# A change to a kernel

A Trainium2 kernel in raw Bass. Each change is traced through the code before it is run; then its result is given, and at the end why.

## The inputs

From the reference program:

~~~python
D_MODEL = 1024
BATCH = 1
SEQ = 1024
DEPTH = 1
DEC_BATCH = 8
DEC_SEQ = 8
PAST_LEN = 4096
PAGE_SIZE = 128
N_HEADS = 8
HEAD_DIM = 64
N_KV_HEADS = 2
GROUP = N_HEADS // N_KV_HEADS
ATTN_DIM = N_HEADS * HEAD_DIM
KV_DIM = N_KV_HEADS * HEAD_DIM
N_IDX_HEADS = 4
IDX_DIM = 64
TOPK_MAX = 256
CONV_DIM = D_MODEL - ATTN_DIM
CONV_WIDTH = 3
MIX_DIM = ATTN_DIM + CONV_DIM
D_FF = 2816
PLE_DIM = 256
ROPE_THETA = 10000.0
RMS_EPS = 1e-6
Q_BLOCK = 128
_SPLITS = (ATTN_DIM, KV_DIM, KV_DIM, N_IDX_HEADS * IDX_DIM, IDX_DIM, N_IDX_HEADS, CONV_DIM, CONV_DIM, CONV_DIM)
PROJ_DIM = ATTN_DIM + 2 * KV_DIM + N_IDX_HEADS * IDX_DIM + IDX_DIM + N_IDX_HEADS + 3 * CONV_DIM
kernel_name = 'hybrid_dsa_shortconv_macaron_step'
_drawn_inputs = setup_inputs
def setup_inputs(seed: int = 0) -> dict:
    key = jax.random.key(seed)
    ks = jax.random.split(key, 32)
    f32 = jnp.float32
    n_pages = PAST_LEN // PAGE_SIZE
    n_pool = (DEC_BATCH * n_pages * 5) // 4
    def nrm(k, shape, scale):
        return jax.random.normal(k, shape, f32) * scale
    def gain(k, shape):
        return 1.0 + 0.05 * jax.random.normal(k, shape, f32)
    page_table = jax.random.permutation(ks[0], n_pool)[:DEC_BATCH * n_pages].reshape(DEC_BATCH, n_pages).astype(jnp.int32)
    return {
        'x_prompt': nrm(ks[1], (BATCH, SEQ, D_MODEL), 1.0),
        'x_sample': nrm(ks[2], (DEC_BATCH, DEC_SEQ, D_MODEL), 1.0),
        'cache_k': nrm(ks[3], (DEPTH, n_pool, PAGE_SIZE, N_KV_HEADS, HEAD_DIM), 1.0),
        'cache_v': nrm(ks[4], (DEPTH, n_pool, PAGE_SIZE, N_KV_HEADS, HEAD_DIM), 1.0),
        'cache_idx_k': nrm(ks[5], (DEPTH, n_pool, PAGE_SIZE, IDX_DIM), 1.0),
        'state_conv': nrm(ks[6], (DEPTH, DEC_BATCH, CONV_WIDTH - 1, CONV_DIM), 1.0),
        'page_table': page_table,
        'p_prompt': nrm(ks[7], (DEPTH, BATCH, SEQ, PLE_DIM), 1.0),
        'p_sample': nrm(ks[8], (DEPTH, DEC_BATCH, DEC_SEQ, PLE_DIM), 1.0),
        'g_ffn1': gain(ks[9], (DEPTH, D_MODEL)),
        'w1_gate': nrm(ks[10], (DEPTH, D_MODEL, D_FF), D_MODEL ** -0.5),
        'w1_up': nrm(ks[11], (DEPTH, D_MODEL, D_FF), D_MODEL ** -0.5),
        'w1_down': nrm(ks[12], (DEPTH, D_FF, D_MODEL), D_FF ** -0.5),
        'g_mix': gain(ks[13], (DEPTH, D_MODEL)),
        'w_in': nrm(ks[14], (DEPTH, D_MODEL, PROJ_DIM), D_MODEL ** -0.5),
        'conv_w': nrm(ks[15], (DEPTH, CONV_WIDTH, CONV_DIM), CONV_WIDTH ** -0.5),
        'w_out': nrm(ks[16], (DEPTH, MIX_DIM, D_MODEL), MIX_DIM ** -0.5),
        'g_ffn2': gain(ks[17], (DEPTH, D_MODEL)),
        'w2_gate': nrm(ks[18], (DEPTH, D_MODEL, D_FF), D_MODEL ** -0.5),
        'w2_up': nrm(ks[19], (DEPTH, D_MODEL, D_FF), D_MODEL ** -0.5),
        'w2_down': nrm(ks[20], (DEPTH, D_FF, D_MODEL), D_FF ** -0.5),
        'g_ple': gain(ks[21], (DEPTH, D_MODEL)),
        'w_ple_gate': nrm(ks[22], (DEPTH, D_MODEL, D_MODEL), D_MODEL ** -0.5),
        'w_ple_proj': nrm(ks[23], (DEPTH, PLE_DIM, D_MODEL), PLE_DIM ** -0.5),
        'g_final': gain(ks[24], (D_MODEL,)),
    }
def setup_inputs(seed=0):
    import zlib
    import numpy as np
    out = dict(_drawn_inputs(seed))
    spreads = {}
    factors = {'g_ffn2': 3.735, 'g_ple': 7.362}
    for name, (base, spread) in spreads.items():
        noise = np.random.default_rng([zlib.crc32(name.encode()), seed]).standard_normal(out[name].shape)
        drawn = base * np.exp(spread * noise) if base else spread * noise
        out[name] = __import__('jax').numpy.asarray(drawn.astype(out[name].dtype))
    for name, factor in factors.items():
        out[name] = (out[name] * factor).astype(out[name].dtype)
    return out
~~~

## The kernel

This version passes the check below. Parts that the changes do not touch are left out, as marked.

~~~python
import numpy as np
import concourse.bass as bass
from concourse import mybir
from contextlib import ExitStack
f32, f32r, bf16, i32 = mybir.dt.float32, mybir.dt.float32r, mybir.dt.bfloat16, mybir.dt.int32
ALU, ACT, AX = mybir.AluOpType, mybir.ActivationFunctionType, mybir.AxisListType
D, FF = 1024, 2816
SEQ, NB, DT = 1024, 8, 8
T = SEQ + NB * DT
KT, FT = D // 128, FF // 128
PAIRS = FT // 2
PAST, PAGE = 4096, 128
PAGES = PAST // PAGE
NPOOL = NB * PAGES * 5 // 4
TOPK = 256
HALF = PAST // 2
HW = HALF + DT
NS = PAST + DT
CH = [(0, 364), (364, 362), (726, 362)]
N_IN, N_OUT, N_PLE = 21, 8, 8
T_K, T_Q, T_V, T_CONV = 3, 4, 8, 9
NEG = -3.0e38
STRUCK = -3.3e38
OFF = -float(2 ** 100)
W_READY = 16 + 1
DVE_LO = {4: 1, 7: 4}
POOL_LO = [kt for kt in range(KT) if kt not in DVE_LO.values()]
# ... lines 28 to 56 left out
def first_norm():
    for c in range(3):
        for m in range(KT):
            yield "down", c, m
        yield "sums", c, 0
        yield "spread", c, 0
        for kt in range(KT):
            yield "scale", c, kt
def program(nc, x_in, consts_in, ident_in, sel_in, wg_in, ptab_in, rope_in, w_gu, w_d, w_ring, w_pp,
            idx_pages, kv_pages, p_in, y_out, k_out, v_out, ik_out, conv_out, x_spill, idx_flat):
    ctx = ExitStack()
    with ctx:
        def at(name, shape, dt, offset):
            return nc.alloc_sbuf_tensor_at(name, shape, dt, offset=16512 + offset)
        def sem(name):
            return ctx.enter_context(nc.semaphore(name))
        ones = at("ones", [128, 128], f32, 0)
        consts = at("consts", [128, 64], f32, 512)
        eps = at("eps", [128, 1], f32, 768)
        zero = at("zero", [128, 1], f32, 800)
        ident = at("ident", [128, 2, 128], f32, 832)
        tri = ident[:, 1, :]
        sel = at("sel", [128, NB, 64], bf16, 1856)
        conv_st = at("conv_st", [128, 4, NB, 2], f32, 2880)
        iw = at("iw", [128, 9, 4], f32, 3136)
        conv_new = at("conv_new", [128, 4, 18], f32, 3296)
        ptab = at("ptab", [1, NB * PAGES], i32, 3584)
        m8 = at("m8", [128, 8], f32, 4608)
        mx = at("mx", [128, 2], f32, 4640)
        nb = at("nb", [128, 2], f32, 4672)
        rs = at("rs", [128, 2], f32, 4704)
        ri = at("ri", [128, 2], f32, 4736)
        mx9 = at("mx9", [64, 2, 9], f32, 4768)
        tau = at("tau", [128, 1], f32, 4864)
        cnt = at("cnt", [128, 8], f32, 4896)
        cstmp = at("cstmp", [128, 2, NB, 2], f32, 4928)
        wgt = at("wgt", [128, 2, 128], f32, 5056)
        x = at("x", [128, KT, T], f32, 6144)
        convf = at("convf", [128, 4, T], f32, 6144)
        tb = [at(f"tb{i}", [128, T], f32, 23552 + 4352 * i) for i in range(4)]
        attn = at("attn", [128, 4, T], f32, 23552)
        xn_hi = at("xn_hi", [128, KT, T], f32r, 40960)
        xn_lo = at("xn_lo", [128, KT, T], f32r, 75776)
        h_hi = at("h_hi", [128, 2, T], f32r, 135168)
        h_lo = at("h_lo", [128, 2, T], f32r, 143872)
        gu_hi = [at(f"gu_hi{s}", [128, 2, KT, 128], f32r, o) for s, o in enumerate((168960, 110592))]
# ... lines 103 to 111 left out
        sq_last = [at(f"sq_last{kt}", [128, T], f32, 152576 + 4352 * kt) for kt in range(KT)]
        sq = [sq_low, sq_high, sq_low, sq_high, sq_last]
        diag = at("diag", [128, 3, 128], f32, 206848)
        ssq = at("ssq", [128, T], f32, 208384)
        rstd = at("rstd", [128, 2, 2, 3], f32, 6080)
        wi_hi = [at(f"wi_hi{s}", [128, KT, 128], f32r, 110592 + 4096 * s) for s in range(2)]
        wi_lo = [at(f"wi_lo{s}", [128, KT, 128], f32r, 118784 + 4096 * s) for s in range(2)]
        wraw = [at(f"wraw{s}", [128, KT, 128], f32, 126976 + 4096 * s) for s in range(2)]
        rope = at("rope", [128, 2, T], f32, 135168)
        qT = at("qT", [128, 4, T], f32, 143872)
        kT = at("kT", [128, T], f32, 161280)
        iqT = at("iqT", [128, 2, T], f32, 165632)
        ikT = at("ikT", [128, T], f32, 174336)
        iwT = at("iwT", [128, T], f32, 187136)
        V = at("V", [128, 8, 128], f32, 178688)
        vT = at("vT", [128, T], f32, 182784)
        scores = at("scores", [128, 4608], f32, 187136)
        rl = at("rl", [128, 2, 512], f32, 205568)
        iqbd = at("iqbd", [128, 4, 64], f32, 209664)
        ikn = at("ikn", [128, 4, DT], f32, 210688)
        Wm = at("Wm", [128, 2, 64], f32, 210816)
        WT = at("WT", [128, 2, 128], f32, 211328)
        kn = at("kn", [128, NB * DT], f32, 212352)
        idxp = [at(f"idxp{s}", [128, 4, 512], f32, 40960 + 8192 * s) for s in range(2)]
        R = [at(f"R{s}", [128, 2, 512], f32, 57344 + 4096 * s) for s in range(2)]
        S0 = at("S0", [128, HW], f32, 65536)
        Wk = at("Wk", [128, HW], f32, 73760)
        eqb = at("eqb", [128, HW], bf16, 81984)
        cum = at("cum", [128, HW], f32, 86112)
        vals = at("vals", [128, TOPK], f32, 94336)
        valsB = at("valsB", [64, TOPK], f32, 95360)
        smask = at("smask", [128, HW], bf16, 96384)
        qbd = at("qbd", [128, NB, 64], f32, 100512)
        vn = at("vn", [DT, NB, 128], f32, 102560)
        Sx = [at("Sx0", [128, 1024], f32, 205568), at("Sx1", [128, 1024], f32, 40960)]
        PT = [at("PT0", [128, 8, 128], f32, 45056), at("PT1", [128, 8, 128], f32, 49152)]
        Sa = [at(f"Sa{s}", [64, NS], f32, 40960 + 16416 * s) for s in range(2)]
# ... lines 149 to 157 left out
        ps = ctx.enter_context(nc.psum_tensor("ps", [128, 8, 512], f32))
        gain = lambda k, kt: consts[:, k * KT + kt:k * KT + kt + 1]
        tap = lambda j, w: consts[:, 40 + 3 * j + w:41 + 3 * j + w]
        causal8 = consts[64:128, 52:60]
        def block_cols(b):
            o = 128 * (b * (b + 1) // 2)
            return scores[:, o:o + 128 * (b + 1)]
        x_loaded = [sem(f"x_loaded{c}") for c in range(3)]
        consts_loaded, sel_loaded, sel_ready, memset_done = sem("consts_loaded"), sem("sel_loaded"), sem("sel_ready"), sem("memset_done")
        sq_done, ssq_done, sums_done, rms_done, recip_done = sem("sq_done"), sem("ssq_done"), sem("sums_done"), sem("rms_done"), sem("recip_done")
        diag_done, spread_done, xnf_done, xn_hi_done = sem("diag_done"), sem("spread_done"), sem("xnf_done"), sem("xn_hi_done")
        xn_pool, xn_dve = sem("xn_pool"), sem("xn_dve")
        F = []
        for f in range(2):
            F.append({n: sem(f"ffn{f}_{n}") for n in (
                "gu_loaded", "d_loaded", "gu_hi_done", "gu_ready", "d_hi_done", "d_ready", "gate_done", "up_done",
                "silu_done", "hmul_done", "h_hi_done", "h_ready", "down_done", "acc_done")})
        idx_gathered, x_spilled, rope_loaded = sem("idx_gathered"), sem("x_spilled"), sem("rope_loaded")
        wi_loaded = [sem(f"wi_loaded{s}") for s in range(2)]
        wi_hi_done, wi_ready, z_done, z_free = sem("wi_hi_done"), sem("wi_ready"), sem("z_done"), sem("z_free")
        iw_out, iw_done, iw_copied = sem("iw_out"), sem("iw_done"), sem("iw_copied")
        rope_step, rope_dve = sem("rope_step"), sem("rope_dve")
        rope_pstep, rope_pool, conv_step, conv_done = sem("rope_pstep"), sem("rope_pool"), sem("conv_step"), sem("conv_done")
        idx_mm, idx_relu, idx_acc = sem("idx_mm"), sem("idx_relu"), sem("idx_acc")
        prep_zero, prep_dve, wt_done, wm_t, wm_ready = sem("prep_zero"), sem("prep_dve"), sem("wt_done"), sem("wm_t"), sem("wm_ready")
        kn_ready, qbd_zero, qbd_ready, s0_pad = sem("kn_ready"), sem("qbd_zero"), sem("qbd_ready"), sem("s0_pad")
        v_t, v_copied = sem("v_t"), sem("v_copied")
        idx_loaded = [sem(f"idx_loaded{s}") for s in range(2)]
        si_mm, si_relu, si_w, si_evac = sem("si_mm"), sem("si_relu"), sem("si_w"), sem("si_evac")
        top_step = sem("top_step")
        qk_done, smax_done, nb_done, exp_done, ri_done, norm_done = sem("qk_done"), sem("smax_done"), sem("nb_done"), sem("exp_done"), sem("ri_done"), sem("norm_done")
        tr_done, pt_done, pv_done, o_done, mask_ready = sem("tr_done"), sem("pt_done"), sem("pv_done"), sem("o_done"), sem("mask_ready")
        stop_step, smask_ready = sem("stop_step"), sem("smask_ready")
        kv_loaded = [sem(f"kv_loaded{s}") for s in range(3)]
        s_mm, s_evac, s_mx, s_nb, s_exp, s_ri, s_norm = sem("s_mm"), sem("s_evac"), sem("s_mx"), sem("s_nb"), sem("s_exp"), sem("s_ri"), sem("s_norm")
        s_tr, s_pt, s_pv, s_o = sem("s_tr"), sem("s_pt"), sem("s_pv"), sem("s_o")
        x_back, mix_hi, mixa_ready, mixc_ready, wo_added = [sem(f"x_back{j}") for j in range(4)], sem("mix_hi"), sem("mixa_ready"), sem("mixc_ready"), sem("wo_added")
        pe_loaded, pe_hi_done, pe_ready = sem("pe_loaded"), sem("pe_hi_done"), sem("pe_ready")
        pp_loaded = [sem(f"pp_loaded{s}") for s in range(2)]
        pp_hi_done, pp_ready = sem("pp_hi_done"), sem("pp_ready")
        pg_done, pj_done, sig_done, pmul_done, ple_done = sem("pg_done"), sem("pj_done"), sem("sig_done"), sem("pmul_done"), sem("ple_done")
        stored = sem("stored")
        y_stored = sem("y_stored")
        def wait(eng, s, v):
            if v > 0:
                eng.wait_ge(s, v)
        def x_final(eng, k, c, m):
            if k == 0:
                eng.wait_ge(x_loaded[c], 16)
            elif k in (1, 3):
                eng.wait_ge(F[k // 2]["acc_done"], 2 + 24 * (PAIRS - 1) + 8 * c + m + 1)
            elif k == 2:
                eng.wait_ge(wo_added, 3 * m + c + 1)
            else:
                eng.wait_ge(ple_done, 3 * m + c + 1)
        def steps_to(k, c, m, tiles):
            return 3 * tiles * k + (3 * m + c + 1 if k in (2, 4) else tiles * c + m + 1)
        def add_square(eng, k, c, m):
            if m == 0:
                return
            o, n = CH[c]
            done = steps_to(k, c, m - 1, KT - 1)
            eng.wait_ge(sq_done, steps_to(k, c, m, KT))
            wait(eng, ssq_done, done - 1)
            eng.tensor_tensor(ssq[:, o:o + n], (sq[k][0] if m == 1 else ssq)[:, o:o + n], sq[k][m][:, o:o + n], ALU.add).then_inc(ssq_done, 1)
        def normed(eng, k, c):
            eng.wait_ge(xn_pool, len(POOL_LO) * (3 * k + c + 1))
            eng.wait_ge(xn_dve, len(DVE_LO) * (3 * k + c + 1))
# ... lines 226 to 233 left out
            def page_numbers(first):
                return nc.values_load_multi_w_load_instructions(ptab[0:1, bass.ds(first, 8)], engines=(mybir.EngineType.SP,),
                                                                min_val=0, max_val=NPOOL - 1)[1]
            def gather(i, j):
                for r, page in enumerate(page_numbers(i * PAGES + j)):
                    sp.dma_start(idx_flat[bass.ds(i, 1), :, bass.ds(j * PAGE + r * PAGE, PAGE)],
                                 idx_pages[bass.ds(page, 1)]).then_inc(idx_gathered, 16)
            def ffn_loads(f, i, beside):
                with sp.Fori(0, 2) as s:
                    sp.wait_ge(F[f]["gu_ready"], i * 2 + s + 1)
                    sp.dma_start(raw_gu[:, :, :, :], w_gu[f][bass.ds(i * 2 + s, 1)].rearrange("o p a k n -> p (o a) k n")).then_inc(F[f]["gu_loaded"], 16)
                    if beside:
                        gather(i, s * 8)
                with sp.Fori(0, 2) as s:
                    sp.wait_ge(F[f]["d_ready"], i * 2 + s + 1)
                    sp.dma_start(raw_d[:, :], w_d[f][bass.ds(i * 2 + s, 1)].rearrange("o p n -> p (o n)")).then_inc(F[f]["d_loaded"], 16)
                    if beside:
                        gather(i, s * 8 + 16)
# ... lines 252 to 256 left out
            def ring_load(w):
                wait(sp, wi_ready, w - 1)
                sp.dma_start(wraw[w % 2][:, :, :], w_ring[w]).then_inc(wi_loaded[w % 2], 16)
# ... lines 260 to 277 left out
            def idx_load(kc):
                wait(sp, si_mm, 2 * (kc - 1))
                sp.dma_start(idxp[kc % 2][:, :, :],
                             idx_flat[:, :, kc * 512:kc * 512 + 512].rearrange("(pr b) d k -> (b d) pr k", b=2)).then_inc(idx_loaded[kc % 2], 16)
            for kc in range(8):
                idx_load(kc)
            def kv_load(b):
                with sp.Fori(0, PAGES // 8) as j:
                    for r, page in enumerate(page_numbers(j * 8 + b * PAGES)):
                        sp.dma_start(kv[b % 3][:, bass.ds(j * 8 + r, 1), :], kv_pages[bass.ds(page, 1)].rearrange("o p n -> p o n")).then_inc(kv_loaded[b % 3], 16)
# ... lines 288 to 327 left out
        def _(pool):
# ... lines 329 to 331 left out
            def norm(k, order):
                for what, c, m in order:
                    o, n = CH[c]
                    if what == "down" and k and m in (2, 4, 6):
                        add_square(nc.gpsimd, k, c, m)
                    elif what == "scale" and m in POOL_LO and k < 4:
                        pool.wait_ge(xn_hi_done, KT * (3 * k + c) + m + 1)
                        nc.gpsimd.tensor_tensor(xn_lo[:, m, o:o + n], sq[k][m][:, o:o + n], xn_hi[:, m, o:o + n].bitcast(f32), ALU.subtract).then_inc(xn_pool, 1)
            def ffn(f):
                s_ = F[f]
                pool.drain().then_inc(s_["gu_ready"], 1)
                pool.drain().then_inc(s_["d_ready"], 1)
                def split_gu(i, s):
                    pool.wait_ge(s_["gu_loaded"], i * 32 + 16 * (s + 1))
                    pool.wait_ge(s_["up_done"], i * 6 + (3 * s + 1))
                    nc.gpsimd.tensor_tensor(gu_hi[s][:, :, :, :], raw_gu[:, :, :, :], zero[:, :].unsqueeze(2).unsqueeze(3).to_broadcast([128, 2, KT, 128]), ALU.add).then_inc(s_["gu_hi_done"], 1)
                    pool.wait_ge(s_["gu_hi_done"], i * 2 + (s + 1))
                    nc.gpsimd.tensor_tensor(gu_lo[s][:, :, :, :], raw_gu[:, :, :, :], gu_hi[s][:, :, :, :].bitcast(f32), ALU.subtract).then_inc(s_["gu_ready"], 1)
                def split_d(i):
                    pool.wait_ge(s_["down_done"], i * 24 + W_READY)
                    for s in range(2):
                        pool.wait_ge(s_["d_loaded"], i * 32 + 16 * (s + 1))
                        nc.gpsimd.tensor_tensor(d_hi[:, s, :], raw_d[:, :], zero[:, :].to_broadcast([128, D]), ALU.add).then_inc(s_["d_hi_done"], 1)
                        pool.wait_ge(s_["d_hi_done"], i * 2 + (s + 1))
                        nc.gpsimd.tensor_tensor(d_lo[:, s, :], raw_d[:, :], d_hi[:, s, :].bitcast(f32), ALU.subtract).then_inc(s_["d_ready"], 1)
# ... lines 357 to 367 left out
            def ring_lo(w):
                pool.wait_ge(wi_hi_done, w + 1)
                nc.gpsimd.tensor_tensor(wi_lo[w % 2][:, :, :], wraw[w % 2][:, :, :], wi_hi[w % 2][:, :, :].bitcast(f32), ALU.subtract).then_inc(wi_ready, 1)
# ... lines 371 to 376 left out
            def step(ins, s, count):
                count[0] += 1
                ins.then_inc(s, 1)
                pool.wait_ge(s, count[0])
            rsteps, csteps = [0], [0]
            g = nc.gpsimd
            for t in range(T_K, N_IN):
                if t in range(T_K, T_V):
# ... lines 385 to 390 left out
                    step(g.tensor_tensor(zs[:, :], zs[:, :], rope[:, 1, :], ALU.mult), rope_pstep, rsteps)
                    g.tensor_tensor(dst, z[:, :], zs[:, :], ALU.add).then_inc(rope_pool, 1)
                    if t == T_K:
                        pool.wait_ge(rope_pool, 1)
                        g.tensor_copy(kn[:, :], kT[:, SEQ:T]).then_inc(kn_ready, 1)
                if t >= T_CONV and (t - T_CONV) % 3 == 2:
# ... lines 397 to 407 left out
                    for lag in (1, 2):
# ... lines 409 to 411 left out
                        st(g.tensor_tensor(us(yb)[:, :, 0:lag], us(yb)[:, :, 0:lag], cstmp[:, lag - 1, :, 2 - lag:2], ALU.add))
                    g.tensor_tensor(convf[:, j, :], yb[:, :], cb[:, :], ALU.mult).then_inc(conv_done, 1)
                if t + 2 < N_IN:
                    ring_lo(t + 2)
# ... lines 416 to 426 left out
            for u in range(64):
                n = 128 * (u // 8 + 1)
                pool.wait_ge(ri_done, u + 1)
                g.tensor_scalar(Sx[u % 2][:, 0:n], Sx[u % 2][:, 0:n], ri[:, u % 2:u % 2 + 1], None, ALU.mult).then_inc(norm_done, 1)
            ring_lo(N_IN)
            for c, (o, n) in enumerate(CH):
# ... lines 433 to 448 left out
        def _(act):
            A = nc.scalar.activation
# ... lines 451 to 453 left out
            def square(k, c, m):
                o, n = CH[c]
                x_final(act, k, c, m)
                A(sq[k][m][:, o:o + n], x[:, m, o:o + n], ACT.Square).then_inc(sq_done, 1)
            def norm(k, order, step_square):
                for what, c, m in order:
                    o, n = CH[c]
                    if what == step_square:
                        square(k, c, KT - 1 if k in (2, 4) else m)
                    elif what == "sums":
                        act.wait_ge(sums_done, 3 * k + c + 1)
                        A(rstd[:, c % 2, 0, :], ps[:, c, 0:3], ACT.Sqrt, bias=eps[:, :], scale=1.0 / D).then_inc(rms_done, 1)
                    elif what == "scale" and k < 4:
                        act.wait_ge(xnf_done, KT * (3 * k + c) + m + 1)
                        A(xn_hi[:, m, o:o + n], sq[k][m][:, o:o + n], ACT.Copy).then_inc(xn_hi_done, 1)
# ... lines 469 to 481 left out
            def ring_hi(w):
                act.wait_ge(wi_loaded[w % 2], 16 * (w // 2 + 1))
                if w in (0, N_IN + N_OUT):
                    act.wait_ge(F[w // N_IN]["up_done"], 4 + 6 * PAIRS)
                elif w < N_IN + N_OUT:
                    wait(act, z_done, 3 * (w - 1))
                else:
                    wait(act, pg_done, 3 * (w - 1 - N_IN - N_OUT))
                A(wi_hi[w % 2][:, :, :], wraw[w % 2][:, :, :], ACT.Copy).then_inc(wi_hi_done, 1)
# ... lines 491 to 534 left out
                evac(t)
                ring_hi(t + 2)
            q = 0
            normed(act, 1, 2)
            for b in range(2, 8):
                for h in range(4):
                    for o in range(0, 128 * (b + 1), 512):
                        n = min(512, 128 * (b + 1) - o)
                        act.wait_ge(idx_mm, q + 1)
                        wait(act, idx_acc, q - 1)
                        A(rl[:, q % 2, 0:n], ps[:, 6 + q % 2, 0:n], ACT.Relu).then_inc(idx_relu, 1)
                        q += 1
            for t in range(3, N_IN):
                evac(t)
                if t + 2 < N_IN:
                    ring_hi(t + 2)
            for i in range(2):
                act.wait_ge(v_t, i + 1)
                A(V[:, 4 * i:4 * i + 4, :].rearrange("p a b -> p (a b)"), ps[:, 6 + i, :], ACT.Copy).then_inc(v_copied, 1)
            for i in range(2):
                act.wait_ge(v_t, 3 + i)
                A(vn[:, 4 * i:4 * i + 4, :].rearrange("p a b -> p (a b)"), ps[0:DT, 6 + i, :], ACT.Copy).then_inc(v_copied, 1)
            for kc in range(9):
                n = 512 if kc < 8 else DT
                for gr in range(2):
                    act.wait_ge(si_mm, 2 * kc + gr + 1)
                    if gr == 0:
                        wait(act, si_w, kc - 1)
                    A(R[kc % 2][:, gr, 0:n], ps[:, 2 * (kc % 2) + gr, 0:n], ACT.Relu).then_inc(si_relu, 1)
                act.wait_ge(si_w, kc + 1)
                half, o = (kc // 4, (kc % 4) * 512) if kc < 8 else (1, HALF)
                A(S0[64 * half:64 * half + 64, o:o + n], ps[64 * half:64 * half + 64, 4 + kc % 2, 0:n], ACT.Copy).then_inc(si_evac, 1)
            G = 0
            def pt_evac(u, G):
                nblk = u // 8 + 1
                for o in range(0, nblk, 4):
                    k = min(4, nblk - o)
                    act.wait_ge(tr_done, G + 1)
                    if o == 0:
                        wait(act, pv_done, u - 1)
                    A(PT[u % 2][:, o:o + k, :].rearrange("p a b -> p (a b)"), ps[:, 4 + G % 2, 0:128 * k], ACT.Copy).then_inc(pt_done, 1)
                    G += 1
                return G
            for u in range(65):
                if u < 64:
                    n = 128 * (u // 8 + 1)
                    act.wait_ge(nb_done, u + 1)
                    A(Sx[u % 2][:, 0:n], Sx[u % 2][:, 0:n], ACT.Exp, bias=nb[:, u % 2:u % 2 + 1], scale=0.125,
                      accum_out=rs[:, u % 2:u % 2 + 1]).then_inc(exp_done, 1)
                if u >= 1:
                    G = pt_evac(u - 1, G)
            for b in range(NB + 1):
                if b < NB:
                    act.wait_ge(s_nb, b + 1)
                    A(Sa[b % 2][:, :], Sa[b % 2][:, :], ACT.Exp, bias=nb[0:64, b % 2:b % 2 + 1], scale=0.125,
                      accum_out=rs[0:64, b % 2:b % 2 + 1]).then_inc(s_exp, 1)
                if b >= 1:
                    a = b - 1
# ... lines 593 to 624 left out
            def ple_hi(m):
                if m:
                    ring_hi(N_IN + N_OUT + m)
                act.wait_ge(pp_loaded[m % 2], 16 * (m // 2 + 1))
                wait(act, pj_done, 3 * (m - 1))
                A(pp_hi[m % 2][:, :, :], pp_raw[m % 2][:, :, :], ACT.Copy).then_inc(pp_hi_done, 1)
# ... lines 631 to 633 left out
            def sigmoid(m, c):
                o, n = CH[c]
                act.wait_ge(pg_done, 3 * m + c + 1)
                wait(act, pmul_done, 3 * (m - 1) + c + 1)
                A(silu[:, c, 0:n], ps[:, c, 0:n], ACT.Sigmoid).then_inc(sig_done, 1)
# ... lines 639 to 650 left out
        def _(dve):
            v = nc.vector
            dve.wait_ge(consts_loaded, 16 * 5)
            def norm(k, order, add):
                for what, c, m in order:
                    o, n = CH[c]
# ... lines 657 to 674 left out
                    elif what == "scale":
                        dve.wait_ge(spread_done, 3 * k + c + 1)
                        out = sq[k][m][:, o:o + n] if k < 4 else y[:, m, o:o + n]
                        v.scalar_tensor_tensor(out=out, in0=x[:, m, o:o + n], scalar=gain(k, m),
                                               in1=ps[:, 3 + c, 0:n], op0=ALU.mult, op1=ALU.mult).then_inc(xnf_done, 1)
                        if k < 4 and m in DVE_LO:
                            kt = DVE_LO[m]
                            dve.wait_ge(xn_hi_done, KT * (3 * k + c) + kt + 1)
                            v.tensor_tensor(xn_lo[:, kt, o:o + n], sq[k][kt][:, o:o + n], xn_hi[:, kt, o:o + n].bitcast(f32), ALU.subtract).then_inc(xn_dve, 1)
            def ffn(f):
                s_ = F[f]
                dve.drain().then_inc(s_["hmul_done"], 3)
                dve.drain().then_inc(s_["acc_done"], 2)
                def h_parts(i):
                    for s in range(2):
                        for c, (o, n) in enumerate(CH):
                            u = i * 6 + (3 * s + c)
                            dve.wait_ge(s_["silu_done"], u + 1)
                            dve.wait_ge(s_["up_done"], u + 5)
                            v.tensor_tensor(hf[:, c, 0:n], silu[:, c, 0:n], ps[:, 3 + c, 0:n], ALU.mult).then_inc(s_["hmul_done"], 1)
                            dve.wait_ge(s_["h_hi_done"], u + 1)
                            v.tensor_tensor(h_lo[:, s, o:o + n], hf[:, c, 0:n], h_hi[:, s, o:o + n].bitcast(f32), ALU.subtract).then_inc(s_["h_ready"], 1)
                def add(i, c, m):
                    o, n = CH[c]
                    dve.wait_ge(s_["down_done"], i * 24 + (W_READY + 8 * c + m + 1))
                    v.scalar_tensor_tensor(out=x[:, m, o:o + n], in0=ps[:, 6 + m % 2, 0:n], scalar=0.5,
                                           in1=x[:, m, o:o + n], op0=ALU.mult, op1=ALU.add).then_inc(s_["acc_done"], 1)
                with dve.Fori(0, PAIRS - 1) as i:
                    h_parts(i)
# ... lines 704 to 709 left out
            def step(ins, s):
                count[id(s)] = count.get(id(s), 0) + 1
                ins.then_inc(s, 1)
                dve.wait_ge(s, count[id(s)])
# ... lines 714 to 718 left out
            for t in range(3):
# ... lines 720 to 723 left out
                step(v.tensor_tensor(zs[:, :], zs[:, :], rope[:, 1, :], ALU.mult), rope_step)
                v.tensor_tensor(dst, z[:, :], zs[:, :], ALU.add).then_inc(rope_dve, 1)
            dve.wait_ge(iw_done, 1)
            v.tensor_copy(iw[:, :, :], ps[:, 6, 0:288].rearrange("p (a b) -> p a b", b=32)[:, :, 0:4]).then_inc(iw_copied, 1)
# ... lines 728 to 738 left out
            for gr in range(2):
                for h in range(4):
                    pick = lambda a: a[:, gr, :].rearrange("p (b h t) -> p b h t", h=4, t=DT)[:, :, h, :]
                    last = v.tensor_scalar(pick(WT), pick(wgt), iw[:, 8, h:h + 1], None, ALU.mult)
            last.then_inc(wt_done, 1)
            q = 0
            for b in range(2, 8):
                sc = block_cols(b)
                for h in range(4):
                    for o in range(0, 128 * (b + 1), 512):
# ... lines 749 to 751 left out
                        if h == 0:
                            v.tensor_scalar(sc[:, o:o + n], rl[:, q % 2, 0:n], iw[:, b, 0:1], None, ALU.mult).then_inc(idx_acc, 1)
                        else:
                            v.scalar_tensor_tensor(out=sc[:, o:o + n], in0=rl[:, q % 2, 0:n], scalar=iw[:, b, h:h + 1],
                                                   in1=sc[:, o:o + n], op0=ALU.mult, op1=ALU.add).then_inc(idx_acc, 1)
                        q += 1
                dve.wait_ge(idx_acc, q)
                last = v.tensor_tensor(sc[:, 128 * b:], sc[:, 128 * b:], tri, ALU.add)
            last.then_inc(top_step, 1)
            count[id(top_step)] = 1
            dve.wait_ge(wm_t, 1)
            for gr in range(2):
                last = v.tensor_copy(Wm[:, gr, :], ps[:, 6, 128 * gr + 64:128 * gr + 128])
            last.then_inc(wm_ready, 1)
            dve.wait_ge(top_step, 1)
            m0, m1 = block_cols(0), block_cols(1)
            v.tensor_scalar(m0, tri, OFF, None, ALU.max)
            v.memset(m1[:, 0:128], 0.0)
            v.tensor_scalar(m1[:, 128:256], tri, OFF, None, ALU.max)
            for b in range(2, 8):
                sc = block_cols(b)
                with dve.Fori(0, TOPK // 32) as i:
                    for r in range(4):
                        v.max(m8[:, :], sc)
                        dve.drain()
                        v.match_replace(sc, m8[:, :], sc, STRUCK)
                        dve.drain()
                v.tensor_scalar(sc, sc, -3.2e38, OFF, ALU.is_ge, ALU.mult)
            dve.drain()
            dve.wait_ge(si_evac, 9)
            dve.wait_ge(s0_pad, 1)
            step(v.tensor_tensor(S0[64:128, HALF:HW], S0[64:128, HALF:HW], causal8, ALU.add), stop_step)
            def o_evac(k):
                dve.wait_ge(pv_done, 2 * k + 2)
                b, g_ = divmod(k, 4)
                v.tensor_copy(attn[:, g_, 128 * b:128 * b + 128], ps[:, 6 + k % 2, 0:128]).then_inc(o_done, 1)
            groups = [0]
            for u in range(64):
                groups.append(groups[-1] + (u // 8 + 1 + 3) // 4)
            dve.wait_ge(conv_done, 4)
            for u in range(64):
                n = 128 * (u // 8 + 1)
                s = u % 2
                dve.wait_ge(qk_done, u + 1)
                if u >= 2:
                    dve.wait_ge(tr_done, groups[u - 1])
                v.tensor_tensor_reduce(out=Sx[s][:, 0:n], in0=ps[:, 2 * s:2 * s + 2, :].rearrange("p a b -> p (a b)")[:, 0:n],
                                       in1=block_cols(u // 8), scale=1.0, scalar=NEG, op0=ALU.add, op1=ALU.max,
                                       accum_out=mx[:, s:s + 1]).then_inc(smax_done, 1)
                dve.wait_ge(smax_done, u + 1)
                v.tensor_scalar(nb[:, s:s + 1], mx[:, s:s + 1], -0.125, None, ALU.mult).then_inc(nb_done, 1)
                cur = S0 if u < 2 else Wk
                r = u // 2
                if u % 2 == 0:
                    step(v.max(vals[:, 8 * r:8 * r + 8], cur[:, :]), stop_step)
                else:
                    step(v.match_replace(Wk[:, :], vals[:, 8 * r:8 * r + 8], cur[:, :], STRUCK), stop_step)
                dve.wait_ge(exp_done, u + 1)
                v.reciprocal(ri[:, s:s + 1], rs[:, s:s + 1]).then_inc(ri_done, 1)
# ... lines 811 to 813 left out
            st(v.tensor_copy(valsB[:, :], vals[64:128, ::-1]))
            st(v.tensor_tensor(valsB[:, :], valsB[:, :], vals[0:64, :], ALU.max))
            st(v.tensor_reduce(tau[0:64, :], valsB[:, :], axis=AX.X, op=ALU.min))
            st(v.tensor_copy(tau[64:128, :], tau[0:64, :]))
            st(v.tensor_scalar(Wk[:, :], S0[:, :], tau[:, :], None, ALU.is_gt, ALU.add, accum_out=cnt[:, 0:1]))
            st(v.tensor_scalar(eqb[:, :], S0[:, :], tau[:, :], None, ALU.is_equal, ALU.add, accum_out=cnt[:, 1:2]))
            v.tensor_copy(cnt[0:64, 2:3], cnt[64:128, 0:1])
            v.tensor_copy(cnt[64:128, 2:3], cnt[0:64, 0:1])
            v.memset(cnt[0:64, 3:4], 0.0)
            st(v.tensor_copy(cnt[64:128, 3:4], cnt[0:64, 1:2]))
            st(v.tensor_tensor(cnt[:, 4:5], cnt[:, 0:1], cnt[:, 2:3], ALU.add))
            st(v.tensor_tensor(cnt[:, 4:5], cnt[:, 4:5], cnt[:, 3:4], ALU.add))
            st(v.tensor_scalar(cnt[:, 5:6], cnt[:, 4:5], -1.0, float(TOPK), ALU.mult, ALU.add))
            st(v.tensor_tensor_scan(cum[:, :], eqb[:, :], eqb[:, :], 0.0, ALU.add, ALU.max))
            st(v.scalar_tensor_tensor(out=cum[:, :], in0=cum[:, :], scalar=cnt[:, 5:6], in1=eqb[:, :], op0=ALU.is_le, op1=ALU.mult))
            st(v.tensor_tensor(Wk[:, :], Wk[:, :], cum[:, :], ALU.add))
            v.tensor_scalar(smask[:, :], Wk[:, :], -1.0, -OFF, ALU.add, ALU.mult).then_inc(smask_ready, 1)
            o_evac(31)
            def s_out(b):
                dve.wait_ge(s_pv, b + 1)
                for n in range(2):
                    last = v.tensor_copy(attn[64 * n:64 * n + 64, :, SEQ + 8 * b:SEQ + 8 * b + 8],
                                         ps[64 * n:64 * n + 64, 6 + b % 2, 32 * n:32 * n + 32].rearrange("p (g t) -> p g t", t=DT))
                last.then_inc(s_o, 1)
            dve.wait_ge(smask_ready, 1)
            for b in range(NB):
                s = b % 2
                for kc in range(9):
# ... lines 842 to 846 left out
                    v.tensor_scalar(Sa[s][:, 512 * kc:512 * kc + n], ps[0:64, q % 4, 0:n], 1.0, None, ALU.mult, ALU.max,
                                    accum_out=mx9[:, s, kc:kc + 1]).then_inc(s_evac, 1)
                dve.wait_ge(s_evac, 9 * (b + 1))
                v.tensor_reduce(mx[0:64, s:s + 1], mx9[:, s, :], axis=AX.X, op=ALU.max).then_inc(s_mx, 1)
                dve.wait_ge(s_mx, b + 1)
                v.tensor_scalar(nb[0:64, s:s + 1], mx[0:64, s:s + 1], -0.125, None, ALU.mult).then_inc(s_nb, 1)
                dve.wait_ge(s_exp, b + 1)
                v.reciprocal(ri[0:64, s:s + 1], rs[0:64, s:s + 1]).then_inc(s_ri, 1)
                dve.wait_ge(s_ri, b + 1)
                v.tensor_scalar(Sa[s][:, :], Sa[s][:, :], ri[0:64, s:s + 1], None, ALU.mult).then_inc(s_norm, 1)
                if b >= 1:
                    s_out(b - 1)
# ... lines 859 to 862 left out
            def residual(m, c):
                o, n = CH[c]
                w = N_IN + m
                dve.wait_ge(x_back[m // 2], 16)
                dve.wait_ge(z_done, 3 * w + c + 1)
                v.tensor_tensor(x[:, m, o:o + n], ps[:, (3 * w + c) % 6, 0:n], x[:, m, o:o + n], ALU.add).then_inc(wo_added, 1)
            for m in range(N_OUT - 1):
                for c in range(3):
# ... lines 871 to 877 left out
            def embed(m, c):
                o, n = CH[c]
                q = 3 * m + c
                dve.wait_ge(sig_done, q + 1)
                dve.wait_ge(pj_done, q + 1)
                v.tensor_tensor(hf[:, c, 0:n], silu[:, c, 0:n], ps[:, 3 + c, 0:n], ALU.mult).then_inc(pmul_done, 1)
                dve.wait_ge(pmul_done, q + 1)
                v.tensor_tensor(x[:, m, o:o + n], x[:, m, o:o + n], hf[:, c, 0:n], ALU.add).then_inc(ple_done, 1)
            for m in range(N_PLE - 1):
                for c in range(3):
# ... lines 888 to 894 left out
        def _(pe):
            mm = nc.tensor.matmul
            def split_mm(out, hi, lo, mhi, mlo, first, last):
                mm(out, hi, mhi, start=first, stop=False)
                mm(out, hi, mlo, start=False, stop=False)
                return mm(out, lo, mhi, start=False, stop=last)
# ... lines 901 to 932 left out
                def down(i, c, m):
                    o, n = CH[c]
                    if m == 0:
                        pe.wait_ge(s_["h_ready"], i * 6 + (3 + c + 1))
                    pe.wait_ge(s_["acc_done"], i * 24 + (8 * c + m + 1))
                    for s in range(2):
                        last = split_mm(ps[:, 6 + m % 2, 0:n], d_hi[:, s, 128 * m:128 * m + 128], d_lo[:, s, 128 * m:128 * m + 128],
                                        h_hi[:, s, o:o + n], h_lo[:, s, o:o + n], s == 0, s == 1)
                    last.then_inc(s_["down_done"], 1)
# ... lines 942 to 948 left out
            def ring_tile(par, bank0, ready, free):
                ready()
                for c, (o, n) in enumerate(CH):
                    free(c)
                    for kt in range(KT):
                        last = split_mm(ps[:, (bank0 + c) % 6, 0:n], wi_hi[par][:, kt, :], wi_lo[par][:, kt, :],
                                        xn_hi[:, kt, o:o + n], xn_lo[:, kt, o:o + n], kt == 0, kt == KT - 1)
                    last.then_inc(z_done, 1)
            pe.wait_ge(memset_done, 1)
            def ffn_free(f):
                pe.drain().then_inc(F[f]["down_done"], W_READY)
                pe.drain().then_inc(F[f]["up_done"], 4)
            ffn_free(0)
            norm(0, first_norm(), None)
            ffn(0)
            for t in range(3):
                def free(c, t=t):
                    if t == 0:
                        normed(pe, 1, c)
                    wait(pe, z_free, 3 * t + c - 5)
# ... lines 969 to 1012 left out
            def si_logits(kc):
                n = 512 if kc < 8 else DT
                if kc < 8:
                    pe.wait_ge(idx_loaded[kc % 2], 16 * (kc // 2 + 1))
                for gr in range(2):
                    wait(pe, si_relu, 2 * (kc - 2) + gr + 1)
                    for pr in range(2):
                        rhs = idxp[kc % 2][:, 2 * gr + pr, :] if kc < 8 else ikn[:, 2 * gr + pr, :]
                        last = mm(ps[64 * pr:64 * pr + 64, 2 * (kc % 2) + gr, 0:n], iqbd[:, 2 * gr + pr, :], rhs, start=True, stop=True)
                    last.then_inc(si_mm, 1)
# ... lines 1023 to 1036 left out
            def qk(u):
                b, r = divmod(u, 8)
                g_, n_ = divmod(r, 2)
                wait(pe, smax_done, u - 1)
                for a, o in enumerate(range(0, 128 * (b + 1), 512)):
                    n = min(512, 128 * (b + 1) - o)
                    last = mm(ps[:, 2 * (u % 2) + a, 0:n], qT[64 * n_:64 * n_ + 64, g_, 128 * b:128 * b + 128],
                              kT[64 * n_:64 * n_ + 64, o:o + n], start=True, stop=True)
                last.then_inc(qk_done, 1)
            G = 0
# ... lines 1047 to 1069 left out
            def s_qk(b):
                pe.wait_ge(kv_loaded[b % 3], 16 * PAGES * (b // 3 + 1))
                for kc in range(9):
                    q = 9 * b + kc
                    n = 512 if kc < 8 else DT
                    half, o = (kc // 4, (kc % 4) * 512) if kc < 8 else (1, HALF)
                    wait(pe, s_evac, q - 3)
                    out = ps[0:64, q % 4, 0:n]
                    rhs = kv[b % 3][:, 4 * kc:4 * kc + 4, 0:128] if kc < 8 else kn[:, DT * b:DT * b + DT]
                    mm(out, qbd[:, b, :], rhs, start=True, stop=False)
                    mm(out, sel[64 * half:64 * half + 64, b, :], smask[64 * half:64 * half + 64, o:o + n], start=False, stop=True).then_inc(s_mm, 1)
# ... lines 1081 to 1103 left out
            def free(c, m):
                if m == 0:
                    pe.wait_ge(mixa_ready, c + 1)
                    pe.wait_ge(mixc_ready, c + 1)
                wait(pe, wo_added, 3 * m + c - 5)
# ... lines 1109 to 1111 left out
            def tile_part(bank, par, what, c):
                o, n = CH[c]
                for kt in range(0, KT // 2) if what == "head" else range(KT // 2, KT):
                    last = split_mm(ps[:, bank, 0:n], wi_hi[par][:, kt, :], wi_lo[par][:, kt, :],
                                    xn_hi[:, kt, o:o + n], xn_lo[:, kt, o:o + n], kt == 0, kt == KT - 1)
                return last
            w_last = N_IN + N_OUT - 1
            pe.wait_ge(wi_ready, w_last + 1)
            def wo_part(what, c, m):
                if what == "head":
                    free(c, N_OUT - 1)
                last = tile_part((3 * w_last + c) % 6, w_last % 2, what, c)
                if what == "rest":
                    last.then_inc(z_done, 1)
            norm(2, tile_tail(), wo_part)
            ffn(1)
            def proj(m, c):
                o, n = CH[c]
                for kt in range(2):
                    last = split_mm(ps[:, 3 + c, 0:n], pp_hi[m % 2][:, kt, :], pp_lo[m % 2][:, kt, :],
                                    pe_hi[:, kt, o:o + n], pe_lo[:, kt, o:o + n], kt == 0, kt == 1)
                last.then_inc(pj_done, 1)
            def gate(m, what, c):
                w = N_IN + N_OUT + m
                if what == "head":
                    if m == 0:
                        normed(pe, 3, c)
                    wait(pe, pmul_done, 3 * (m - 1) + c + 1)
                last = tile_part(c, w % 2, what, c)
                if what == "rest":
                    last.then_inc(pg_done, 1)
# ... lines 1143 to 1153 left out
            def last_part(what, c, m):
                gate(N_PLE - 1, what, c)
                if what == "rest":
                    proj(N_PLE - 1, c)
            norm(4, tile_tail(), last_part)
def kernel(**inputs):
# ... lines 1160 to 1163 left out
    def tokens(prompt, sample, width):
        both = np.concatenate([prompt.reshape(-1, width), sample.reshape(-1, width)])
        return np.ascontiguousarray(both.reshape(T, width // 128, 128).transpose(2, 1, 0))
    def tiles(w):
        return w.reshape(w.shape[0] // 128, 128, -1, 128).transpose(2, 1, 0, 3)
# ... lines 1169 to 1194 left out
    pos = np.concatenate([np.arange(SEQ), np.tile(PAST + np.arange(DT), NB)]).astype(np.float32)
# ... lines 1196 to 1213 left out
    t = {k: nc.dram_tensor("in_" + k, a.shape, mybir.dt.from_np(a.dtype), kind="ExternalInput").ap() for k, a in arrays.items()}
    outs = {"y": (128, KT, T), "k": (128, T), "v": (128, T), "ik": (64, T), "conv": (128, 4, 18)}
    o = {k: nc.dram_tensor("out_" + k, s, f32, kind="ExternalOutput").ap() for k, s in outs.items()}
    x_spill = nc.dram_tensor("x_spill", (128, KT, T), f32, kind="Internal").ap()
    idx_flat = nc.dram_tensor("idx_flat", (NB, 64, PAST), f32, kind="Internal").ap()
# ... lines 1219 to 1231 left out
~~~

## The check

Each version is built for the chip and then run in the instruction-level simulator with its race detector on. The run must end, and the outputs must be finite and agree with the reference within bounds. A version can fail by a data race, a semaphore race, a deadlock, NaN or inf, wrong values, a read of memory that it has not written, or a refusal by the build. The simulator fills memory that was never written with NaN and refuses most reads of bytes that still belong to an earlier tile.

## Change 1, to the kernel above

~~~diff
--- before.py
+++ after.py
@@ -81,7 +81,6 @@
         iw = at("iw", [128, 9, 4], f32, 3136)
         conv_new = at("conv_new", [128, 4, 18], f32, 3296)
         ptab = at("ptab", [1, NB * PAGES], i32, 3584)
-        m8 = at("m8", [128, 8], f32, 4608)
         mx = at("mx", [128, 2], f32, 4640)
         nb = at("nb", [128, 2], f32, 4672)
         rs = at("rs", [128, 2], f32, 4704)
@@ -127,6 +126,15 @@
         vT = at("vT", [128, T], f32, 182784)
         scores = at("scores", [128, 4608], f32, 187136)
         rl = at("rl", [128, 2, 512], f32, 205568)
+        junk = at("junk", [128, 1024], bf16, 205568)
+        reached = at("reached", [128, 6], f32, 4608)
+        bit_f = at("bit_f", [128, 6], f32, 4640)
+        room = at("room", [128, 6], f32, 4672)
+        keep = at("keep", [128, 6], i32, 4704)
+        thr = at("thr", [128, 6], i32, 4736)
+        cand = at("cand", [128, 6], i32, 4768)
+        bit_i = at("bit_i", [128, 6], i32, 4896)
+        ties = at("ties", [128, 1024], mybir.dt.float16, 207616)
         iqbd = at("iqbd", [128, 4, 64], f32, 209664)
         ikn = at("ikn", [128, 4, DT], f32, 210688)
         Wm = at("Wm", [128, 2, 64], f32, 210816)
@@ -768,15 +776,50 @@
             v.tensor_scalar(m0, tri, OFF, None, ALU.max)
             v.memset(m1[:, 0:128], 0.0)
             v.tensor_scalar(m1[:, 128:256], tri, OFF, None, ALU.max)
+            def reach(cand_f, op, out):
+                for b in range(2, 8):
+                    last = v.tensor_scalar(junk[:, 0:128 * (b + 1)], block_cols(b), cand_f[:, b - 2:b - 1], None, op, ALU.add,
+                                           accum_out=out[:, b - 2:b - 1])
+            v.memset(bit_f[:, :], float(2 ** 31))
+            v.memset(cand[:, :].bitcast(f32), 0.0)
+            dve.drain()
+            reach(cand[:, :].bitcast(f32), ALU.is_ge, reached)
+            dve.drain()
+            v.tensor_scalar(thr[:, :], reached[:, :], TOPK - 0.5, -1.0, ALU.is_lt, ALU.mult)
+            v.tensor_scalar(bit_f[:, :], bit_f[:, :], 0.5, None, ALU.mult)
+            dve.drain()
+            v.tensor_copy(bit_i[:, :], bit_f[:, :])
+            dve.drain()
+            v.tensor_tensor(cand[:, :], thr[:, :], bit_i[:, :], ALU.bitwise_xor)
+            dve.drain()
+            with dve.Fori(0, 31) as i:
+                reach(cand[:, :].bitcast(f32), ALU.is_ge, reached)
+                dve.drain()
+                v.scalar_tensor_tensor(out=keep[:, :], in0=reached[:, :], scalar=TOPK - 0.5, in1=bit_f[:, :], op0=ALU.is_ge, op1=ALU.mult)
+                dve.drain()
+                v.tensor_scalar(bit_f[:, :], bit_f[:, :], 0.5, None, ALU.mult)
+                v.tensor_tensor(thr[:, :], thr[:, :], keep[:, :], ALU.bitwise_xor)
+                dve.drain()
+                v.tensor_copy(bit_i[:, :], bit_f[:, :])
+                dve.drain()
+                v.tensor_tensor(cand[:, :], thr[:, :], bit_i[:, :], ALU.bitwise_xor)
+                dve.drain()
+            t_f = thr[:, :].bitcast(f32)
+            reach(t_f, ALU.is_gt, reached)
+            dve.drain()
+            v.tensor_scalar(room[:, :], reached[:, :], -1.0, float(TOPK), ALU.mult, ALU.add)
+            dve.drain()
             for b in range(2, 8):
-                sc = block_cols(b)
-                with dve.Fori(0, TOPK // 32) as i:
-                    for r in range(4):
-                        v.max(m8[:, :], sc)
-                        dve.drain()
-                        v.match_replace(sc, m8[:, :], sc, STRUCK)
-                        dve.drain()
-                v.tensor_scalar(sc, sc, -3.2e38, OFF, ALU.is_ge, ALU.mult)
+                sc, n, t = block_cols(b), 128 * (b + 1), t_f[:, b - 2:b - 1]
+                v.tensor_scalar(junk[:, 0:n], sc, t, None, ALU.is_equal)
+                dve.drain()
+                v.tensor_tensor_scan(ties[:, 0:n], junk[:, 0:n], junk[:, 0:n], 0.0, ALU.add, ALU.max)
+                dve.drain()
+                v.scalar_tensor_tensor(out=ties[:, 0:n], in0=ties[:, 0:n], scalar=room[:, b - 2:b - 1], in1=junk[:, 0:n], op0=ALU.is_gt, op1=ALU.mult)
+                dve.drain()
+                v.scalar_tensor_tensor(out=sc, in0=sc, scalar=t, in1=ties[:, 0:n], op0=ALU.is_lt, op1=ALU.add)
+                dve.drain()
+                v.tensor_scalar(sc, sc, OFF, None, ALU.mult)
             dve.drain()
             dve.wait_ge(si_evac, 9)
             dve.wait_ge(s0_pad, 1)
~~~

### Trace

1. The diff by hunk.
 - Hunk 1 drops `m8`, 32 bytes at 4608.
 - Hunk 2 adds `junk` (bf16, 205568 to 207616) and `ties` (fp16, 207616 to 209664), both over `rl`/`Sx0`. It adds six-column words `reached` 4608, `bit_f` 4640, `room` 4672, `keep` 4704, `thr` 4736, `cand` 4768 and `bit_i` 4896, 24 bytes each.
 - Hunk 3 replaces the 32 rounds of `v.max`/`match_replace` on blocks 2 to 7 by a bitwise threshold search and a tie pass. No semaphore or PSUM bank changes.

2. Small words. `ptab` ends at 3584 + 1024 = 4608, so `reached` (to 4632) clears it. `bit_f` ends at 4664 over `mx`, `room` at 4696 over `nb`, `keep` at 4728 over `rs`, `thr` at 4760 over `ri`, and `cand` at 4792 inside `mx9` (to 4840). `bit_i` ends at 4920 inside `cnt`, below `cstmp` at 4928. Does another engine touch the old names in this window? ACT touches `nb` and `rs` only after `act.wait_ge(nb_done, u + 1)`, and Pool reads `ri` only after `ri_done`. Both counts are raised by Vector instructions that follow the new block and its closing `dve.drain()`. `mx`, `mx9` and `cnt` are written by Vector later.

3. Large words. `junk` and `ties` cover exactly the 4096 bytes of `rl`. ACT's last `rl` write is the q-th relu, and Vector's q-th accumulation consumes it; the wait on `idx_relu` falls in omitted lines. `dve.wait_ge(idx_acc, q)` then makes all `rl` reads complete before `junk` is written. The next printed user is `Sx[0]`, first written by Vector at u = 0 after the drain. This closes on the printed names.

4. Entry to `scores`. `last.then_inc(top_step, 1)` is on the block 7 mask add and `dve.wait_ge(top_step, 1)` still stands ahead of the new code. The Trainium skill (VectorE) says the per-op DRAIN does not make a same-engine read after write safe; here both this wait and the new explicit `dve.drain()` ahead of the first `reach` order it. The wait is kept. The removed block held only drains.

5. First trip. `bit_f` = 2^31 and `cand` = 0.0 are drained, then `reach` counts scores >= 0 per row. `thr` is (count < 255.5) * -1.0 stored as int32: 0 or 0xFFFFFFFF. `bit_f` is halved to 2^30 and drained, `bit_i` copies it, drained, and `cand` becomes 0x40000000 (2.0) or 0xBFFFFFFF (about -2.0). For negative floats, clearing a magnitude bit raises the value, so xor moves upward in both signs.

6. Loop trips. Trip 0 tests bit 30. `keep` is 2^30 or 0, drained before `bit_f` drops to 2^29 and `thr` is xored. Trip 15 tests bit 15 in the same way. Trip 30 tests bit 0; afterwards `bit_f` is 0.5 and the resulting `cand` is never read. Thirty-one trips cover bits 30 to 0. Each power of two is exact in fp32 and in int32.

7. Can a candidate be NaN? In blocks 2 to 7 a causal row has at least 257 unmasked keys, so the 256th value is ordinary. On the negative branch, if 0xBFFFFFFF fails, 0xDFFFFFFF is a huge finite negative that 256 scores do reach, so an exponent bit clears. On the positive branch, values near infinity are not kept. The all-ones `thr` is handled only as int32, and the final `t_f` is finite.

8. Xor legality. All operands are int32 on Vector in SBUF. The Trainium skill (DVE operands page) says XOR is exact on the 32-bit lane in raw-bit mode. The fp32 arithmetic that writes `thr` and `keep` only produces -1, 0 or powers of two.

9. Hazards inside `reach`. Six `tensor_scalar` instructions overwrite `junk` with no drain between them, and nothing reads `junk` there. The skill calls the Vector queue strict FIFO, and says the next op does not start until the pipe empties. So is this a race? A dead output overwritten in queue order has no stale reader. Each `accum_out` goes to its own column of `reached`, and a drain precedes its read. This is the least well-covered access.

10. Other neighbours in the loop. `bit_f` halving and `thr` xor touch different bytes; both follow the drain after the `keep` instruction. `bit_i` and `cand` are each separated from their producers by drains.

11. Tie pass. `reached` becomes the count strictly above t, and `room` = 256 minus that. With 254 above and 3 ties, `room` is 2; the scan over `junk` gives 1, 2, 3, and `is_gt` room times `junk` marks only the third. fp16 holds counts up to 1024 exactly. The scan's operators match the existing `cum` scan, with a 16-bit output; a builder rule on that output is not shown, and the Trainium skill does not say.

12. Result polarity. `sc` becomes (sc < t) + tie dropped, so 1 for rejected and 0 for kept, then times `OFF`. The old line gave 0 to struck entries and `OFF` to the others. Masked keys near -3e38 lie below t and get `OFF`. The earliest ties are kept, like successive `match_replace` passes. Both signs of zero compare equal, so zero ties also agree.

13. Drains in the tie pass. `junk`, scan, mark, and combine are each drained. After `v.tensor_scalar(sc, sc, OFF, ...)` the next block writes `junk`, whose last reader has drained, and reads another block. A final drain precedes the attention loop, whose mask input is therefore landed.

14. Weighing. No fault is established. The riskiest access is the undrained rewriting of `junk` over `rl`, closed by `dve.wait_ge(idx_acc, q)` and by Vector queue order; the fp16 scan output is the remaining build risk. The forecast is a pass.

Verdict before the run: it passes the check (chance of passing: 77 in 100).

### Result

The version failed with a data race.

~~~text
RaceCondition: Single-core race (core 0)
WRITE(junk_132) without proper synchronization with prior op WRITE(junk_132) which is DVE instruction #595, but this WRITE is only synchronized with DVE instructions through #594.
Prior Instruction I-5469 : DVE TensorScalarPtr out=[dt.bfloat16@junk_132_set:[[1024, 128], [1, 384]], dt.float32@reached_133_set:[[6, 128], [1, 1]]] in=[dt.float32@scores_130_set+384:[[4608, 128], [1, 384]], dt.float32@cand_138_set:[[6, 128], [1, 1]]] op0=AluOpType.is_ge reverse0=False op1=AluOpType.add reverse1=False apply_transpose=False is_tensor_scalar_addr=False is_scalar_tensor_tensor=False is_tensor_tensor_scan=False negate_second_output=False 
Current Instruction I-5470 : DVE TensorScalarPtr out=[dt.bfloat16@junk_132_set:[[1024, 128], [1, 512]], dt.float32@reached_133_set+1:[[6, 128], [1, 1]]] in=[dt.float32@scores_130_set+768:[[4608, 128], [1, 512]], dt.float32@cand_138_set+1:[[6, 128], [1, 1]]] op0=AluOpType.is_ge reverse0=False op1=AluOpType.add reverse1=False apply_transpose=False is_tensor_scalar_addr=False is_scalar_tensor_tensor=False is_tensor_tensor_scan=False negate_second_output=False 
~~~

## Why change 1 failed

Another version passed the same check. Against the failing version:

~~~diff
--- before.py
+++ after.py
@@ -126,7 +126,9 @@
         vT = at("vT", [128, T], f32, 182784)
         scores = at("scores", [128, 4608], f32, 187136)
         rl = at("rl", [128, 2, 512], f32, 205568)
-        junk = at("junk", [128, 1024], bf16, 205568)
+        hit = [at(f"hit{b}", [128, 128 * (b + 1)], bf16, o)
+               for b, o in ((2, 5056), (3, 205568), (4, 206592), (5, 207872), (6, 178688), (7, 180480))]
+        equal = at("equal", [128, 1024], bf16, 205568)
         reached = at("reached", [128, 6], f32, 4608)
         bit_f = at("bit_f", [128, 6], f32, 4640)
         room = at("room", [128, 6], f32, 4672)
@@ -192,7 +194,7 @@
         v_t, v_copied = sem("v_t"), sem("v_copied")
         idx_loaded = [sem(f"idx_loaded{s}") for s in range(2)]
         si_mm, si_relu, si_w, si_evac = sem("si_mm"), sem("si_relu"), sem("si_w"), sem("si_evac")
-        top_step = sem("top_step")
+        top_step, hits_done = sem("top_step"), sem("hits_done")
         qk_done, smax_done, nb_done, exp_done, ri_done, norm_done = sem("qk_done"), sem("smax_done"), sem("nb_done"), sem("exp_done"), sem("ri_done"), sem("norm_done")
         tr_done, pt_done, pv_done, o_done, mask_ready = sem("tr_done"), sem("pt_done"), sem("pv_done"), sem("o_done"), sem("mask_ready")
         stop_step, smask_ready = sem("stop_step"), sem("smask_ready")
@@ -558,6 +560,7 @@
                     ring_hi(t + 2)
             for i in range(2):
                 act.wait_ge(v_t, i + 1)
+                act.wait_ge(hits_done, 1)
                 A(V[:, 4 * i:4 * i + 4, :].rearrange("p a b -> p (a b)"), ps[:, 6 + i, :], ACT.Copy).then_inc(v_copied, 1)
             for i in range(2):
                 act.wait_ge(v_t, 3 + i)
@@ -778,8 +781,9 @@
             v.tensor_scalar(m1[:, 128:256], tri, OFF, None, ALU.max)
             def reach(cand_f, op, out):
                 for b in range(2, 8):
-                    last = v.tensor_scalar(junk[:, 0:128 * (b + 1)], block_cols(b), cand_f[:, b - 2:b - 1], None, op, ALU.add,
+                    last = v.tensor_scalar(hit[b - 2][:, :], block_cols(b), cand_f[:, b - 2:b - 1], None, op, ALU.add,
                                            accum_out=out[:, b - 2:b - 1])
+                return last
             v.memset(bit_f[:, :], float(2 ** 31))
             v.memset(cand[:, :].bitcast(f32), 0.0)
             dve.drain()
@@ -805,17 +809,18 @@
                 v.tensor_tensor(cand[:, :], thr[:, :], bit_i[:, :], ALU.bitwise_xor)
                 dve.drain()
             t_f = thr[:, :].bitcast(f32)
-            reach(t_f, ALU.is_gt, reached)
+            last = reach(t_f, ALU.is_gt, reached)
+            last.then_inc(hits_done, 1)
             dve.drain()
             v.tensor_scalar(room[:, :], reached[:, :], -1.0, float(TOPK), ALU.mult, ALU.add)
             dve.drain()
             for b in range(2, 8):
                 sc, n, t = block_cols(b), 128 * (b + 1), t_f[:, b - 2:b - 1]
-                v.tensor_scalar(junk[:, 0:n], sc, t, None, ALU.is_equal)
+                v.tensor_scalar(equal[:, 0:n], sc, t, None, ALU.is_equal)
                 dve.drain()
-                v.tensor_tensor_scan(ties[:, 0:n], junk[:, 0:n], junk[:, 0:n], 0.0, ALU.add, ALU.max)
+                v.tensor_tensor_scan(ties[:, 0:n], equal[:, 0:n], equal[:, 0:n], 0.0, ALU.add, ALU.max)
                 dve.drain()
-                v.scalar_tensor_tensor(out=ties[:, 0:n], in0=ties[:, 0:n], scalar=room[:, b - 2:b - 1], in1=junk[:, 0:n], op0=ALU.is_gt, op1=ALU.mult)
+                v.scalar_tensor_tensor(out=ties[:, 0:n], in0=ties[:, 0:n], scalar=room[:, b - 2:b - 1], in1=equal[:, 0:n], op0=ALU.is_gt, op1=ALU.mult)
                 dve.drain()
                 v.scalar_tensor_tensor(out=sc, in0=sc, scalar=t, in1=ties[:, 0:n], op0=ALU.is_lt, op1=ALU.add)
                 dve.drain()
~~~

The message names I-5469 and I-5470, two `TensorScalarPtr` instructions on DVE. Their sources `scores+384` (384 wide) and `scores+768` (512 wide) and columns 0 and 1 of `reached` identify b = 2 and b = 3 of `reach`. Both write `junk[:, 0:128 * (b + 1)]` from column 0. No drain or semaphore stands between them, so the second is synchronized only through #594, and its overlapping write meets the unordered write #595. The rule comes from the message: a Vector write after write needs synchronization, even for a dead output. The operand `cand` rules out the last call, which takes `thr`; likely this is the first call.

The repair gives each b its own bytes, `hit[b - 2][:, :]`, which removes the overlap rather than hiding it. Calls are already separated by drains. Two of the buffers, at 178688 and 180480, lie in `V`, so `last.then_inc(hits_done, 1)` and `act.wait_ge(hits_done, 1)` hold ACT's copy back.

By the code only the checker objects: no instruction reads `junk` between the six writes, each sum has its own `reached` column, and a drain precedes the later reuse. The skill calls the Vector queue strict FIFO. Not run on a chip.

The trace in hindsight. Step 9 went wrong, and step 14 repeated it. It found the right lines, "Six `tensor_scalar` instructions overwrite `junk` with no drain between them", then closed them with "A dead output overwritten in queue order has no stale reader". That answers whether the values survive, not whether two writes of the same bytes are ordered, which the check lists as a data race.

The step also leaned on "the next op does not start until the pipe empties". The same skill page adds that an op which is not held starts earlier, and that this gap is not a visibility fence. The printed code gave the hint: the removed loop put `dve.drain()` after both `v.max` and `v.match_replace`, so `m8` and `sc` were never rewritten undrained, and the new code drains between its other dependent pairs.

The byte sums of steps 2 and 3, the bit search of steps 5 to 8 and the tie arithmetic of steps 11 and 12 hold on recount.

To carry over. When a Vector loop writes a throwaway output into one raw-Bass buffer several times, check for a drain or semaphore between each pair of writes. This checker reports the write after write even when nothing reads the buffer and the queue is in order.
